# A change to a kernel

A Trainium2 kernel in raw Bass. Each change is traced through the code before it is run; then its result is given, and at the end why.

## The inputs

From the reference program:

~~~python
D_MODEL = 1024
BATCH = 1
SEQ = 512
DEPTH = 2
RG_WIDTH = D_MODEL // 2
RG_BLOCKS = 8
RG_BLOCK = RG_WIDTH // RG_BLOCKS
CONV_WIDTH = 4
RG_C = 8.0
GLA_HEADS = 4
GLA_VDIM = D_MODEL // 2
GLA_KDIM = GLA_VDIM // 2
GLA_HK = GLA_KDIM // GLA_HEADS
GLA_HV = GLA_VDIM // GLA_HEADS
GLA_LOWRANK = 16
GLA_GATE_TAU = 16.0
GLA_CHUNK = 64
EVEN_IN = 2 * RG_WIDTH + 2 * GLA_KDIM + 2 * GLA_VDIM + GLA_LOWRANK
MIX_WIDTH = RG_WIDTH + GLA_VDIM
FOX_HEADS = 16
FOX_HD = D_MODEL // FOX_HEADS
FOX_BLOCK = 128
ODD_IN = 4 * D_MODEL + FOX_HEADS
D_FF = 4 * D_MODEL
N_EVEN = (DEPTH + 1) // 2
N_ODD = DEPTH // 2
ALPHA = (2 * DEPTH) ** 0.25
BETA = (8 * DEPTH) ** -0.25
LN_EPS = 1e-5
RMS_EPS = 1e-6
HEAD_DIM = 64
ATTN_SCALE = HEAD_DIM ** -0.5
ROPE_THETA = 10000.0
Q_BLOCK = 128
NEG_INF = -1e30
NORM_EPS = 1e-6
A_HEADS = D_MODEL // (4 * HEAD_DIM)
A_KV_HEADS = max(1, A_HEADS // 2)
A_WINDOW = 128
B_HEADS = D_MODEL // (4 * HEAD_DIM)
B_KV_HEADS = 1
CMP_STRIDE = 16
SLC_LEN = 64
def setup_inputs(seed=0):
    out = dict(first_inputs(seed))
    for name, value in second_inputs(seed + 1).items():
        if name != "x":
            out[name + "_2"] = value
    return out
def setup_inputs(seed=0):
    import zlib
    import numpy as np
    out = dict(_drawn_inputs(seed))
    spreads = {}
    factors = {'ev_conv_b': 3.51,
     'ev_rg_ba': 54.325,
     'ev_rg_bx': 37.568,
     'ev_gla_w_up': 3.088,
     'ev_gla_b_up': 8.0,
     'ev_gla_norm_g': 6.621,
     'od_b_f': 37.488,
     'od_q_norm_g': 8.0,
     'od_k_norm_g': 8.0,
     'mlp_b1': 3.945,
     'mlp_b2': 2.772,
     'ada_b_2': 3.769,
     'attn_sinks_2': 8.0,
     'cmp_k_w1_2': 4.316,
     'cmp_k_w2_2': 4.387,
     'cmp_pe_k_2': 8.0,
     'cmp_pe_v_2': 8.0,
     'gdn_norm_2': 2.7}
    for name, (base, spread) in spreads.items():
        noise = np.random.default_rng([zlib.crc32(name.encode()), seed]).standard_normal(out[name].shape)
        drawn = base * np.exp(spread * noise) if base else spread * noise
        out[name] = jnp.asarray(drawn.astype(out[name].dtype))
    for name, factor in factors.items():
        out[name] = (out[name] * factor).astype(out[name].dtype)
    return out
~~~

## The kernel

This version passes the check below. Parts that the changes do not touch are left out, as marked.

~~~python
import collections
import numpy as np
import concourse.bass as bass
from concourse import mybir
from concourse.alu_op_type import AluOpType as ALU
P = 128
D = 1024
T = 512
KT = D // P
NTB = T // P
RING = 4
NSPLIT = 3
# ... lines 13 to 21 left out
ALPHA = float((2 * L1) ** 0.25)
# ... lines 23 to 33 left out
class Columns:
    def __init__(self, items):
        self.at, self.n = {}, 0
# ... lines 37 to 43 stand in the diff
VEC1 = Columns([("c", 8), ("ada_b", N_ADA), ("ln_g", 32), ("ln_b", 32), ("conv_w", 16), ("conv_b", 4),
                ("rg_ba", 4), ("rg_bx", 4), ("rg_lam", 4), ("gla_b", 2), ("gla_g", 4), ("gla_up", 256),
                ("fox_bf", 1), ("fox_qg", 1), ("fox_kg", 1), ("mlp_b1", 64), ("mlp_b2", 16), ("c2", 8),
                ("final", 8)])
VEC2 = Columns([("norm_mix", 8), ("norm_ffn", 8), ("conv_w", 48), ("gdn_norm", 1), ("sinks", 4),
                ("A_log", 4), ("dt_bias", 4), ("pe_k", 16), ("pe_v", 16)])
def constants():
    out = np.zeros((P, CONST.n), np.float32)
    def put(name, a, rows=P):
        c, w = CONST.at[name]
        out[:rows, c:c + w] = np.asarray(a, np.float32).reshape(rows, w)
    r, c = np.arange(P)[:, None], np.arange(P)[None, :]
    same = r // 64 == c // 64
# ... lines 57 to 62 stand in the diff
    rot = np.zeros((P, P))
    for h in (0, 64):
        for d in range(32):
# ... lines 66 to 118 left out
    def put(w, *keys):
        panels = panels_of(np.asarray(w))
        per = len(panels) // len(keys)
        assert per * len(keys) == len(panels), keys
        for n, key in enumerate(keys):
            data[key] = list(panels[n * per:(n + 1) * per])
# ... lines 125 to 132 left out
        for half in range(2):
# ... lines 134 to 157 left out
    for half in range(2):
# ... lines 159 to 181 left out
    for key in panel_keys():
# ... lines 183 to 211 left out
        for i, key in enumerate(panels):
# ... lines 213 to 217 left out
        for half in range(2):
# ... lines 219 to 247 left out
class Ledger:
# ... lines 249 to 255 left out
    def step(self, name, by=1):
        sem = self.sem(name)
        self.value[name] += by
        return sem, by
    def mark(self, name, *event, by=1):
        sem = self.sem(name)
        self.value[name] += by
        self.also(name, *event)
        return sem, by
    def also(self, name, *event):
        assert event not in self.made, event
        self.made[event] = (name, self.value[name])
    def last(self, name):
        return self.sem(name), self.value[name]
    def at(self, *event):
        if not self.table:
            return self.sem("unknown"), 1
        name, value = self.table[event]
        return self.sem(name), value
def build(nc, io, table):
    ev = Ledger(nc, table)
    at, mark, step, last = ev.at, ev.mark, ev.step, ev.last
    v, s, g, pe, sp = nc.vector, nc.scalar, nc.gpsimd, nc.tensor, nc.sync
    B = [nc.alloc_psum_tensor(f"bank{k}", [P, 512], F32) for k in range(8)]
    KEYS = panel_keys()
    PANELS = {}
    for n, key in enumerate(KEYS):
# ... lines 283 to 287 left out
    X = sb("residual", [P, KT, T])
# ... lines 289 to 292 left out
    M = sb("mixer_out", [P, KT, T])
    H = sb("hidden", [P, 32, T])
# ... lines 295 to 309 left out
    TMP = sb("tmp", [P, 2, T + 3])
    def const(name, rows=P):
        c, w = CONST.at[name]
        return C[0:rows, c:c + w]
    def vec1(name, a=0, b=None, rows=P):
        c, w = VEC1.at[name]
        return V1[0:rows, c + a:c + (w if b is None else b)]
    def vec2(name, a=0, b=None):
        c, w = VEC2.at[name]
        return V2[:, c + a:c + (w if b is None else b)]
# ... lines 320 to 325 stand in the diff
    chunk = lambda c: slice(c * 64, c * 64 + 64)
    r4 = lambda ap: ap.rearrange("p (b c) -> p b c", b=NTB)
    over = lambda ap: ap.rearrange("p (a c) -> p a c", a=1).broadcast_to([P, 2 * NTB, 64])
    r8 = lambda ap: ap.rearrange("p (n c) -> p n c", n=2 * NTB)
    half = lambda z: slice(64 * z, 64 * z + 64)
    wide = lambda a, n=4: H[:, a:a + n, :].rearrange("p a t -> p (a t)")
    u = lambda k: U[:, k, :]
    mix = lambda k: M[:, k, :]
# ... lines 334 to 343 left out
    def ahead(key):
        turn = split_turn[PANELS[key][-1]]
        i = turn + NSPLIT - 1
        for l in range(L2):
            if turn < hyb_turn(l):
                i = min(i, hyb_turn(l))
        return split_panels[min(i, len(split_panels) - 1)] + 1
# ... lines 351 to 418 left out
    def hyb_items():
        items = []
        add, mul, c0 = const("cmp_add"), const("cmp_mul"), CONST.at["band"][0]
# ... lines 422 to 473 left out
    def hidden_ready(event, n, k, a=0):
        return (*event, a + n - 2) if k == 0 else (*event, a + n - 1) if k == n - 1 else None
    def tensor_program():
# ... lines 477 to 480 left out
        def gemm_bank(key):
            turns.append(key)
            bank_of[key] = B[len(turns) % 2]
            if len(turns) > 2:
                pe.wait_ge(*at("evicted", turns[-3]))
            return bank_of[key]
        def gemm_late(key, order, ready):
# ... lines 488 to 490 left out
            for j in order:
                pe.wait_ge(*at(*ready(j)))
# ... lines 493 to 499 left out
        def gemm(key, x, ktiles=KT, ready=None):
            bank = gemm_bank(key)
            k = 0
            for n in PANELS[key]:
                z = split_turn[n] % NSPLIT
                pe.wait_ge(*at("low", n))
                for j in range(min(KT, ktiles - k)):
                    if ready is not None and ready(k) is not None:
                        pe.wait_ge(*at(*ready(k)))
# ... lines 509 to 516 left out
        def gemm_pair(keys, x, ready):
# ... lines 518 to 520 left out
            for k in range(KT + 2):
                for bank, n, j in zip(banks, used, (k, k - 2)):
                    if not 0 <= j < KT:
                        continue
                    if j == k:
                        pe.wait_ge(*at(*ready(k)))
# ... lines 527 to 561 left out
        def mean_of_sums(bank, event, total, tiles, ready):
            pe.wait_ge(*at("partial", *event))
            pe.matmul(bank[:, :], const("mean"), total, start=True, stop=False, skip_group_check=True)
            for z in range(2):
                pe.wait_ge(*at(*ready(KT - 2 + z)))
                ins = pe.matmul(bank[:, :], const("mean"), tiles[z], start=False, stop=z == 1, skip_group_check=True)
            ins.then_inc(*mark("tensor_means", *event, KT - 1))
# ... lines 569 to 584 stand in the diff
                    gemm_pair([("up", l, 0, 0), ("up", l, 0, 1)], u_split, lambda k: ("norm_out", "ln", i - 1, k))
                for j in range(2 if half == 0 else 0, HALF):
# ... lines 587 to 593 stand in the diff
            gemm(("zl",), u_split)
            n, = PANELS[("rg",)]
            w = take(n)
            for m in range(4):
                pe.wait_ge(*at("xr_conv", m))
                if m == 2:
                    pe.wait_ge(*at("evicted", ("xr", 1)))
# ... lines 601 to 614 left out
            pe.wait_ge(*at("evicted", ("xr", 3)))
            gemm_tok(("v",), 4, 2, 512, ("v",), B[4:8])
            for m in range(2):
                pe.wait_ge(*at("rg_gate", 1, 3))
                pe.wait_ge(*at("evicted", ("zl",)))
# ... lines 620 to 747 left out
        def hybrid(l):
# ... lines 749 to 847 left out
            for a in range(0, FF2_T, HALF):
# ... lines 849 to 855 left out
                for m in range(KT):
                    gemm(("fdown", l, a, m), h_split, tiles,
                               ready=lambda k: hidden_ready(("gup_low", l), tiles, k, a) if m == 0 else None)
            mean_square(("ffn", l))
        def mean_square(event):
            mean_of_sums(B[3], ("ms", *event), H[:, 24, :], (H[:, 30, :], H[:, 31, :]), lambda k: ("x_square", *event, k))
# ... lines 862 to 876 left out
        def delta_step(l, name, *which):
# ... lines 878 to 971 left out
            elif name == "scan":
# ... lines 973 to 982 left out
                for h in range(GH):
                    pe.matmul(bo[:, h * 64:h * 64 + 64], ST2[:, h, :], H[:, h, ck], start=(h == 0), stop=False,
                              skip_group_check=True)
            elif name == "kv":
# ... lines 987 to 994 left out
                for h in range(GH):
                    ins = pe.matmul(bo[:, h * 64:h * 64 + 64], VN[o:o + 64, h, :], qk(l, h)[o:o + 64, 64 * b:64 * b + 64], start=False,
                                    stop=True, skip_group_check=True)
# ... lines 998 to 1003 left out
        layer_norm(1)
        fox()
        project(lambda m: ("fox_out", m), 2, lambda k: ("fox_low", k))
# ... lines 1007 to 1013 stand in the diff
        prepared = 0
        def low(n):
            z = split_turn[n] % NSPLIT
            v.wait_ge(*at("high", n))
            v.tensor_tensor(WLO[:, z, :], ring[:, n % RING, :], WHI[:, z, :].bitcast(F32),
                            ALU.subtract).then_inc(*mark("weights_low", "low", n))
        def modulation(n, col):
# ... lines 1021 to 1024 left out
            v.tensor_tensor_reduce(w, w, SC[:, :], 1.0, vec1("ada_b", col, col + 1), ALU.mult, ALU.add,
                                   MODS[:, col:col + 1]).then_inc(*mark("modulations", "ada", col))
        def prepare(upto):
            nonlocal prepared
            while prepared < upto:
                n = prepared
                prepared += 1
                if KEYS[n][0] == "ada":
                    modulation(n, KEYS[n][1])
                elif n in split_turn:
                    low(n)
        def softplus_neg(sem, out, x, tmp, event):
# ... lines 1037 to 1039 left out
            v.tensor_tensor(out, tmp, out, ALU.subtract).then_inc(*mark(sem, "softplus_neg", event))
            v.wait_ge(*last(sem))
        def conv4(sem, src, tile, wcol, bias, event):
            v.tensor_scalar(tile, src[:, 0:T], wcol(0), bias, ALU.mult,
                            ALU.add if bias is not None else ALU.bypass).then_inc(*step(sem))
# ... lines 1045 to 1048 left out
        def partial_sum(sem, total, tiles, m, event):
            if 1 <= m <= KT - 3:
                if ev.value.get(sem):
                    v.wait_ge(*last(sem))
                v.tensor_tensor(total, tiles(0) if m == 1 else total, tiles(m), ALU.add).then_inc(
                    *(mark(sem, "partial", *event) if m == KT - 3 else step(sem)))
        def square_sum(event, m):
            if 1 <= m <= KT - 3:
                v.wait_ge(*at("x_square", *event, m))
            partial_sum("vector_sums", H[:, 24, :], lambda k: H[:, 24 + k, :], m, ("ms", *event))
        def residual(key, i, m, event):
            prepare(ahead(key))
            v.wait_ge(*at("evicted", key))
            v.scalar_tensor_tensor(X[:, m, :], X[:, m, :], ALPHA, TMP[:, m % 2, 0:T], ALU.mult,
                                   ALU.add).then_inc(*mark("residual", *event))
        def gated(key, m, gcol_, event):
            prepare(ahead(key))
            v.wait_ge(*at("gemm", key))
# ... lines 1067 to 1076 stand in the diff
                v.wait_ge(*last("modulations"))
                v.tensor_tensor(LNG, gcol_, mod[:, 8:16], ALU.mult).then_inc(*step("modulations"))
                v.tensor_tensor(LNS, bcol, mod[:, 8:16], ALU.mult).then_inc(*step("modulations"))
                v.wait_ge(*last("modulations"))
                v.tensor_tensor(LNS, LNS, mod[:, 0:8], ALU.add).then_inc(*mark("modulations", "ln_shift", i))
                v.tensor_scalar(RB, bcol, ALPHA, None, ALU.mult).then_inc(*mark("modulations", "res_bias", i))
                v.wait_ge(*last("modulations"))
            v.wait_ge(*at("ln_r", i))
            if mod is not None:
                norm_split(("ln", i), lambda k: LNG[:, k:k + 1], lambda k: LNS[:, k:k + 1], ln_root(i))
            if i in (1, 3):
                for k in range(KT):
                    ln_scale(i, k, gcol_)
# ... lines 1090 to 1101 stand in the diff
                    tile_low(k - 1)
# ... lines 1103 to 1109 stand in the diff
                *mark("vector_norm", *event))
        def hidden_low(at_, tmp, high, event):
            v.wait_ge(*at(*high))
            v.tensor_tensor(HSPLIT[:, 1, at_, :], tmp, HSPLIT[:, 0, at_, :].bitcast(F32), ALU.subtract).then_inc(
                *mark("vector_mlp", *event))
        def mlp(l, i, mod):
            for half in range(2):
                for j in range(HALF):
                    key = ("up", l, half, j)
                    prepare(ahead(key))
                    h = TMP[:, j % 2, 0:T]
                    v.wait_ge(*at("evicted", key))
                    v.tensor_tensor(h, h, h, ALU.mult).then_inc(*mark("vector_mlp", "up_square", l, half, j))
                    hidden_low(j, h, ("up_high", l, half, j), ("up_low", l, half, j))
                    if half == 0 and j < KT:
                        ln_scale(i - 1, j, vec1("ln_g", 8 * i - 8, 8 * i))
                if half == 0:
                    gb = COL[:, 72:80]
                    v.wait_ge(*last("modulations"))
                    v.tensor_tensor(gb, mod[:, 16:24], vec1("mlp_b2", 8 * l, 8 * l + 8), ALU.mult).then_inc(
                        *step("modulations"))
                    v.wait_ge(*last("modulations"))
                    v.tensor_tensor(gb, gb, RB, ALU.add).then_inc(*mark("modulations", "mlp_gate", l))
                for m in range(KT):
# ... lines 1134 to 1146 stand in the diff
            softplus_neg(sem, LS, vec1("rg_lam"), COL[:, 68:72], "rg_lam")
            v.tensor_scalar(LS, LS, -8.0, None, ALU.mult).then_inc(*mark(sem, "rg_log"))
            prepare(ahead(("xr", 3)))
            for m in range(4):
                v.wait_ge(*at("evicted", ("xr", m)))
                conv4(sem, TMP[:, m % 2, :], H[:, XR + m, :], lambda j: vec1("conv_w", 4 * j + m, 4 * j + m + 1),
                      vec1("conv_b", m, m + 1), ("xr_conv", m))
# ... lines 1154 to 1156 left out
            prepare(ahead(("zl",)))
# ... lines 1158 to 1161 left out
            v.tensor_scalar(r, th, -1.0, 1.0, ALU.mult, ALU.add).then_inc(*step(sem))
# ... lines 1163 to 1170 left out
            for m in range(4):
                v.tensor_tensor_scan(M[:, m, :], H[:, AT_ + m, :], H[:, IT + m, :], 0.0, ALU.mult, ALU.add).then_inc(
# ... lines 1173 to 1177 left out
            for m in range(2):
# ... lines 1179 to 1181 left out
                v.tensor_tensor_scan(bc, const("chunk_reset"), la, 0.0, ALU.mult, ALU.add).then_inc(
                    *mark(sem, "gla_cum", m))
            for m in range(2):
# ... lines 1185 to 1192 left out
                v.tensor_tensor(t3, bc3[:, :, GLA_CH - 1:GLA_CH].broadcast_to([P, 8, GLA_CH]), bc3,
                                ALU.subtract).then_inc(*mark(sem, "gla_end", m))
# ... lines 1195 to 1216 left out
            v.tensor_scalar(th, th, 0.044715, 1.0, ALU.mult, ALU.add).then_inc(*step(sem))
# ... lines 1218 to 1221 left out
            v.scalar_tensor_tensor(th, th, 1.0, yr, ALU.add, ALU.mult).then_inc(*step(sem))
            v.wait_ge(*last(sem))
            v.scalar_tensor_tensor(rgo, th, 0.5, rgo, ALU.mult, ALU.mult).then_inc(*mark(sem, "rg_mix"))
            for hp in range(2):
                for e in range(2):
                    o = H[:, OG[2 * hp + e], :]
                    v.wait_ge(*at("gla_intra", hp, e))
                    v.tensor_tensor(o, o, gla_banks(hp)[2 + e][:, :], ALU.add).then_inc(
# ... lines 1230 to 1232 left out
            for h in range(4):
                v.wait_ge(*at("gla_rms", h))
                o = H[:, OG[h], :]
                v.scalar_tensor_tensor(o, o, vec1("gla_g", h, h + 1), H[:, IT + h, :], ALU.mult, ALU.mult).then_inc(
# ... lines 1237 to 1242 left out
        def paired_attention(name, items, probs, turn_banks, slots, bias, fill, end):
            n, sem = len(items) // 2, "vector_attention"
            for d in range(slots):
                c = 8 * (d % 4)
                if d < n:
                    for z in range(2):
# ... lines 1249 to 1254 left out
                        v.tensor_tensor_reduce(probs[i % 4][:, 0:w], B[2 + z][:, 0:w], it["mask"], -1.0, it.get("least", 3.0e38),
                                               ALU.add, ALU.min, COL[:, c + z:c + z + 1]).then_inc(*mark(sem, *name, "max", i))
# ... lines 1257 to 1287 left out
        def fox():
# ... lines 1289 to 1292 left out
            v.tensor_tensor_scan(NF, const("ones", FOX_H)[:, 0:1].broadcast_to([FOX_H, T]), H[0:FOX_H, 30, :], 0.0,
                                 ALU.mult, ALU.add).then_inc(*mark(sem, "forget"))
# ... lines 1295 to 1308 left out
            def bias(i):
# ... lines 1310 to 1478 left out
        def delta_step(l, name, *which):
# ... lines 1480 to 1489 left out
            if name == "rows":
# ... lines 1491 to 1493 left out
                for b in range(NTB):
                    v.scalar_tensor_tensor(pk(e, PM)[:, 64 * b:64 * b + 64], gb_(h)[:, 256 + 64 * b:320 + 64 * b],
                                           c4(ngc)[:, b, h:h + 1], const("decay_mask"), ALU.add, ALU.add).then_inc(
# ... lines 1497 to 1506 left out
            elif name == "kk":
# ... lines 1508 to 1513 left out
                else:
# ... lines 1515 to 1517 left out
                    v.tensor_tensor(r8(U2[:, XTM, :]), over(const("ident64")), r8(U2[:, XM, :]), ALU.subtract).then_inc(
                        *mark(sem, "gdn_xtm", l, h))
                    ev.also(sem, "gdn_xtm", l, h - 1)
# ... lines 1521 to 1532 left out
            elif name == "q":
# ... lines 1534 to 1536 left out
                v.tensor_tensor(pk(e, XM), pk(e, XM), ga(h)[:, 0:256], ALU.subtract).then_inc(*mark(sem, "gdn_xm", l, h, k + 1))
                v.tensor_tensor(pk(e, XTM), pk(e, XTM), gb_(h)[:, 0:256], ALU.subtract).then_inc(
                    *mark(sem, "gdn_xtm_k", l, h, k))
            elif name == "last":
                v.wait_ge(*at("gdn_last", l, which[0]))
                for e, h in enumerate(which[0]):
                    v.tensor_tensor(pk(e, XTM), pk(e, XTM), gb_(h)[:, 0:256], ALU.subtract).then_inc(
# ... lines 1544 to 1548 left out
            elif name == "scan":
# ... lines 1550 to 1552 left out
                v.tensor_tensor(VN[o:o + 64, :, :], H[o:o + 64, UT:UT + GH, blk(b)],
                                B[0][o:o + 64, :].rearrange("p (h e) -> p h e", h=GH), ALU.subtract).then_inc(
# ... lines 1555 to 1562 left out
            elif name == "kv":
                c, = which
                if c < 7:
                    after_c = state[(c + 1) % 2]
                    v.wait_ge(*at("scan_kv", l, c))
                    v.tensor_tensor(after_c, after_c, B[1][:, :].rearrange("p (h e) -> p h e", h=GH), ALU.add).then_inc(
                        *mark(sem, "scan_state", l, c + 1))
                    v.wait_ge(*last(sem))
        v.wait_ge(*at("vec1"))
        c0 = VEC1.at["ada_b"][0]
        scales = V1[:, c0:c0 + 96].rearrange("p (s x) -> p s x", x=24)[:, :, 8:24]
        v.tensor_scalar(scales, scales, 1.0, None, ALU.add).then_inc(*step("modulations"))
        scales = V1[:, c0 + 96:c0 + 192].rearrange("p (s x) -> p s x", x=24)[:, :, 8:16]
        v.tensor_scalar(scales, scales, 1.0, None, ALU.add).then_inc(*step("modulations"))
        v.wait_ge(*last("modulations"))
        for n in range(4):
            for k in (2 * n, 2 * n + 1):
# ... lines 1580 to 1582 left out
                v.tensor_scalar(H[:, STAGE + k, :], X[:, k, :], MODS[:, 8 + k:9 + k], MODS[:, k:k + 1], ALU.mult,
                                ALU.add).then_inc(*mark("vector_start", "u_stage", k))
# ... lines 1585 to 1589 left out
        layer_norm(0, vec1("ln_g", 0, 8), vec1("ln_b", 0, 8), stage_mod(1))
        mlp(0, 1, stage_mod(1))
        layer_norm(1, vec1("ln_g", 8, 16), vec1("ln_b", 8, 16), stage_mod(2))
        fox()
        project(lambda m: ("fox_out", m), 2, stage_mod(2))
# ... lines 1595 to 1602 stand in the diff
        for k in range(KT):
            v.scalar_tensor_tensor(M[:, k, :], X[:, k, :], vec1("final", k, k + 1), R, ALU.mult, ALU.mult).then_inc(
                *mark("vector_norm", "final", k))
    def scalar_program():
# ... lines 1607 to 1613 left out
        def prepare(upto):
            nonlocal prepared
            while prepared < upto:
                n = prepared
                prepared += 1
                if n in split_turn:
                    high(n)
        def evict(key, dst, func=ACT.Copy, view=lambda z: z, **kw):
            prepare(ahead(key))
            s.wait_ge(*at("gemm", key))
            s.activation(dst, view(B_of(key)[:, :]), func, **kw).then_inc(*mark("scalar_evict", "evicted", key))
# ... lines 1625 to 1629 left out
        def input_high(k, src, ready, event):
            s.wait_ge(*at(*ready))
# ... lines 1632 to 1635 left out
        def softplus(sem, x, tmp, event):
# ... lines 1637 to 1640 left out
            s.activation(tmp, tmp, ACT.Ln, bias=1.0).then_inc(*mark(sem, "softplus", event))
        def inv_sqrt(sem, bank, eps, out, event, scale=1.0, key=None):
            s.activation(out, bank[:, :], ACT.Ln, bias=EPS[eps], scale=scale).then_inc(
                *(step(sem) if key is None else mark(sem, "evicted", key)))
            s.wait_ge(*last(sem))
            s.activation(out, out, ACT.Exp, scale=-0.5).then_inc(*mark(sem, *event))
        def residual(key, m, gcol_, bias, before):
            prepare(ahead(key))
            s.wait_ge(*at("gemm", key))
            if before is not None:
                s.wait_ge(*at(*before))
            tmp = TMP[:, m % 2, 0:T]
            if bias is None:
                s.activation(tmp, B_of(key)[:, :], ACT.Copy, scale=gcol_[:, m:m + 1]).then_inc(
                    *mark("scalar_evict", "evicted", key))
            else:
                s.activation(tmp, B_of(key)[:, :], ACT.Identity, scale=gcol_[:, m:m + 1], bias=bias[:, m:m + 1]).then_inc(
                    *mark("scalar_evict", "evicted", key))
# ... lines 1659 to 1679 stand in the diff
                s.activation(UHI[:, k, :], H[:, STAGE + k, :], ACT.Identity, bias=shift[:, k:k + 1]).then_inc(
                    *mark("scalar_norm", "norm_high", *event, k))
        def rms_norm(event, before, shift):
            s.wait_ge(*at("ms", *before, KT - 1))
            inv_sqrt("scalar_norm", B[3], 1e-6, R, ("rms_r", *event))
            if shift is not None:
                norm_high(event, shift)
        def hidden_high(at_, tmp, event):
            s.activation(HSPLIT[:, 0, at_, :], tmp, ACT.Copy).then_inc(*mark("scalar_mlp", *event))
        def mlp(l, i, mod):
            for half in range(2):
                for j in range(HALF):
# ... lines 1692 to 1695 left out
                    evict(("up", l, half, j), h, ACT.Relu, bias=vec1("mlp_b1", b1, b1 + 1))
# ... lines 1697 to 1700 left out
                for m in range(KT):
                    if half == 0:
                        residual(("down", l, 0, m), m, mod[:, 16:24], COL[:, 72:80],
# ... lines 1704 to 1709 stand in the diff
            prepare(ahead(("xr", 3)))
            s.wait_ge(*at("used", PANELS[("xr", 3)][0]))
            for m in range(4):
                s.wait_ge(*(at("conv_edge") if m < 2 else at("xr_conv", m - 2)))
                s.activation(TMP[:, m % 2, 3:3 + T], B[4 + m][:, :], ACT.Copy).then_inc(
                    *mark("scalar_evict", "evicted", ("xr", m)))
            prepare(ahead(("q", 0)))
            for half in range(2):
# ... lines 1718 to 1720 left out
                for m in range(4):
                    s.wait_ge(*at("rg_sum", half, m))
                    s.activation(H[:, (RT, IT)[half] + m, :], B[2 + m][:, :], ACT.Sigmoid,
                                 bias=vec1(("rg_ba", "rg_bx")[half], m, m + 1)).then_inc(*mark(sem, "rg_gate", half, m))
# ... lines 1725 to 1739 left out
            for m in range(2):
# ... lines 1741 to 1743 left out
                s.activation(x, B[2 + m][:, :], ACT.Identity, bias=vec1("gla_b", m, m + 1)).then_inc(*mark(sem, "gla_u", m))
# ... lines 1745 to 1762 left out
            s.wait_ge(*at("evicted", ("yr", 3)))
            s.wait_ge(*at("rg_in"))
            s.activation(th, wide(YR), ACT.Square).then_inc(*mark(sem, "yr_square"))
# ... lines 1766 to 1783 left out
            s.activation(wide(RT), wide(Q), ACT.Square).then_inc(*mark(sem, "gla_square"))
            for h in range(4):
                s.wait_ge(*at("gla_norm", h))
                inv_sqrt(sem, B[2 + h], 1e-6, H[:, IT + h, :], ("gla_rms", h), scale=1.0 / P)
            for h in range(4):
                input_high(4 + h, M[:, 4 + h, :], ("gla_mix", h), ("even_high", 4 + h))
        def paired_attention(name, items, probs, turn_banks, slots, fill, end):
            n, sem = len(items) // 2, "scalar_attention"
            for d in range(slots):
                c = 8 * (d % 4)
                if d < n:
                    for z in range(2):
# ... lines 1796 to 1798 left out
                        s.activation(p, p, ACT.Exp, bias=nm, scale=-1.0, accum_out=COL[:, c + 2 + z:c + 3 + z]).then_inc(
                            *mark(sem, *name, "exp", i))
                        if items[i].get("sink") is not None:
                            s.activation(COL[:, c + 4 + z:c + 5 + z], items[i]["sink"], ACT.Exp, bias=nm).then_inc(
# ... lines 1803 to 1813 left out
        def fox():
# ... lines 1815 to 1826 left out
            def root(hp, z):
# ... lines 1828 to 1864 left out
        def hybrid(l):
# ... lines 1866 to 1986 left out
            for a in range(0, FF2_T, HALF):
                tiles = min(HALF, FF2_T - a)
                for j in range(a, a + tiles):
# ... lines 1990 to 1994 left out
                    s.wait_ge(*at("evicted", ("gup", l, j)))
# ... lines 1996 to 2023 left out
        def delta_step(l, name, *which):
# ... lines 2025 to 2032 left out
            elif name == "tok":
# ... lines 2034 to 2036 left out
                for dst, bank, scale in ((gw(e, VBT), gb_(h), beta), (H[:, KDEC + h, :], ga(h), gle)):
                    if scale is gle:
                        s.wait_ge(*at("gdn_kbg", l, h))
                    for b in range(NTB):
                        ins = s.activation(dst[:, blk(b)], bank[:, blk(b)], ACT.Copy, scale=c4(scale)[:, b, h:h + 1])
                        ins.then_inc(*(mark(sem, "gdn_kdec", l, h) if scale is gle and b == NTB - 1 else step(sem)))
# ... lines 2043 to 2063 left out
            elif name == "kv":
# ... lines 2065 to 2068 left out
                if c in (3, 7):
                    cols = cols_half(c // 4)
                    s.wait_ge(*last(sem))
                    s.activation(U[:, 4:8, cols], M[:, 4:8, cols], ACT.Square).then_inc(*mark(sem, "gdn_square", l, c // 4))
        s.dma_start(SC[:, :], io["c"][0]).then_inc(*mark("c_landed", "c", 0, by=16))
        s.dma_start(V1[:, :], io["vec1"]).then_inc(*mark("vec1_landed", "vec1", by=16))
        for n in range(4):
            s.dma_start(X[:, 2 * n:2 * n + 2, :], io["x"][:, 2 * n:2 * n + 2, :]).then_inc(
# ... lines 2077 to 2088 left out
        layer_norm(0, vec1("ln_b", 0, 8), stage_mod(1))
        mlp(0, 1, stage_mod(1))
        layer_norm(1, vec1("ln_b", 8, 16), stage_mod(2))
# ... lines 2092 to 2096 left out
        s.activation(SC[:, :], SC[:, :], ACT.Silu).then_inc(*mark("scalar_start", "silu_c", 1))
        exp_ln_tables()
        project(lambda m: ("fox_out", m), 2, stage_mod(2), RB)
# ... lines 2100 to 2108 stand in the diff
        for n in range(4):
            s.wait_ge(*at("final", 2 * n + 1))
            s.dma_start(io["out"][:, 2 * n:2 * n + 2, :], M[:, 2 * n:2 * n + 2, :]).then_inc(
# ... lines 2112 to 2117 stand in the diff
        for hd in range(FOX_H):
            if hd >= 4:
# ... lines 2120 to 2130 stand in the diff
                sp.dma_start(PT[:, 0, 0:2 * P], io["cmp2"][l]).then_inc(*mark("cmp2_landed", "cmp2_landed", l, by=16))
            if n >= RING:
                before = KEYS[n - RING]
                if before[0] == "ada":
                    sp.wait_ge(*at("ada", before[1]))
                elif before[0] == "rg":
                    sp.wait_ge(*at("used", n - RING))
                else:
                    sp.wait_ge(*at("low", n - RING))
            sp.dma_start(ring[:, n % RING, :], io["stream"][n]).then_inc(landed[n % RING], 16)
# ... lines 2141 to 2173 left out
~~~

## The check

Each version is built for the chip and then run in the instruction-level simulator with its race detector on. The run must end, and the outputs must be finite and agree with the reference within bounds. A version can fail by a data race, a semaphore race, a deadlock, NaN or inf, wrong values, a read of memory that it has not written, or a refusal by the build. The simulator fills memory that was never written with NaN and refuses most reads of bytes that still belong to an earlier tile.

## Change 1, to the kernel above

~~~diff
--- before.py
+++ after.py
@@ -37,7 +37,7 @@
         for name, width in items:
             self.at[name] = (self.n, width)
             self.n += width
-CONST = Columns([("ident", 128), ("ones", 128), ("mean", 128), ("one64", 128), ("mean64", 128), ("tri", 128),
+CONST = Columns([("ident", 128), ("ones", 128), ("mean", 128), ("mean4", 128), ("one64", 128), ("mean64", 128), ("tri", 128),
                  ("rot", 128), ("band", 128), ("causal", 128), ("decay_mask", 64), ("ident64", 64),
                  ("levels", 6 * 64), ("gla_mask", 64), ("chunk_reset", T), ("cos", T), ("sin", T),
                  ("cmp_add", NTB * N_CMP), ("cmp_mul", NTB * N_CMP), ("eps", 3)])
@@ -57,6 +57,7 @@
     put("ident", r == c)
     put("ones", np.ones((P, P)))
     put("mean", np.full((P, P), 1.0 / D))
+    put("mean4", np.full((P, P), 2.0 / D))
     put("one64", same)
     put("mean64", same / 64.0)
     put("tri", same & (r <= c))
@@ -320,6 +321,8 @@
     ident, ones = const("ident"), const("ones")
     EPS = {1e-5: const("eps")[:, 0:1], 1e-6: const("eps")[:, 1:2]}
     R = TMP[:, 0, 0:T]
+    LN_SUM, LN_SQUARES, LN_LAST, LN_REST, LN_VAR = M[:, 0, :], M[:, 1, :], M[:, 2, :], M[:, 3, :], M[:, 4, :]
+    ln_square_tile = lambda k: LN_LAST if k == KT - 1 else M[:, 1 + k, :]
     ln_root = lambda i: M[:, 7, :] if i in (0, 2) else R
     LNG, LNS, RB = (COL[:, 88 + 8 * z:96 + 8 * z] for z in range(3))
     blk = lambda b: slice(b * P, b * P + P)
@@ -569,16 +572,26 @@
         def mean_step(bank, src, k, event):
             ins = pe.matmul(bank[:, :], const("mean"), src, start=(k == 0), stop=(k == KT - 1), skip_group_check=True)
             ins.then_inc(*mark("tensor_means", *event, k))
+        def ln_shift(i):
+            pe.wait_ge(*at("ln_sum4", i))
+            ins = pe.matmul(B[2][:, :], const("mean4"), LN_SUM, start=True, stop=True)
+            ins.then_inc(*mark("tensor_means", "ln_s", i))
         def layer_norm(i):
-            for k in range(KT):
-                pe.wait_ge(*at("ln_square", i, k))
-                mean_step(B[3], M[:, k, :], k, ("ln_var", i))
-        def ln_mean(i):
-            mean_of_sums(B[2], ("ln_mean", i), M[:, 0, :], (X[:, KT - 2, :], X[:, KT - 1, :]), lambda k: ("res", i, k))
+            pe.wait_ge(*at("ln_part", i))
+            pe.matmul(B[2][:, :], const("mean"), LN_SUM, start=True, stop=False, skip_group_check=True)
+            pe.wait_ge(*at("res", i, KT - 1))
+            ins = pe.matmul(B[2][:, :], const("mean"), X[:, KT - 1, :], start=False, stop=True, skip_group_check=True)
+            ins.then_inc(*mark("tensor_means", "ln_mean", i))
+            pe.wait_ge(*at("ln_sumsq", i))
+            pe.matmul(B[3][:, :], const("mean"), LN_SQUARES, start=True, stop=False, skip_group_check=True)
+            pe.wait_ge(*at("ln_square", i, KT - 1))
+            ins = pe.matmul(B[3][:, :], const("mean"), LN_LAST, start=False, stop=True, skip_group_check=True)
+            ins.then_inc(*mark("tensor_means", "ln_var", i))
         def project(key, i, ready):
             for m in range(KT):
                 gemm(key(m), u_split, ready=ready if m == 0 else None)
-            ln_mean(i)
+                if m == 4:
+                    ln_shift(i)
         def mlp(l, i):
             for half in range(2):
                 if half == 0:
@@ -587,7 +600,8 @@
                     gemm(("up", l, half, j), u_split)
                 for m in range(KT):
                     gemm(("down", l, half, m), h_split, HALF, ready=lambda k: hidden_ready(("up_low", l, half), HALF, k) if m == 0 else None)
-            ln_mean(i)
+                    if half and m == 4:
+                        ln_shift(i)
         def even():
             gemm_four("xr")
             gemm(("q", 0), u_split)
@@ -1007,7 +1021,9 @@
         layer_norm(2)
         mlp(1, 3)
         layer_norm(3)
-        mean_square(("in", 0))
+        for k in range(KT):
+            pe.wait_ge(*at("x_square", "in", 0, k))
+            mean_step(B[3], H[:, 24 + k, :], k, ("ms", "in", 0))
         for l in range(L2):
             hybrid(l)
     def vector_program():
@@ -1067,10 +1083,39 @@
             v.scalar_tensor_tensor(X[:, m, :], B_of(key)[:, :], gcol_[:, m:m + 1], X[:, m, :], ALU.mult,
                                    ALU.add).then_inc(*mark("residual", "evicted", key))
             ev.also("residual", *event)
+        def ln_sum4(i, m):
+            if 1 <= m <= 3:
+                v.wait_ge(*at("res", i, m))
+                v.tensor_tensor(LN_SUM, X[:, 0, :] if m == 1 else LN_SUM, X[:, m, :], ALU.add).then_inc(
+                    *(mark("residual", "ln_sum4", i) if m == 3 else step("residual")))
+        def ln_shift(i, m, alpha):
+            if m == 4:
+                v.wait_ge(*at("ln_s", i))
+                for k in range(5, KT):
+                    if alpha is None:
+                        v.wait_ge(*at("half_res", i, k))
+                        v.tensor_tensor(X[:, k, :], X[:, k, :], B[2][:, :], ALU.subtract).then_inc(
+                            *mark("vector_norm", "ln_pre", i, k))
+                    else:
+                        v.scalar_tensor_tensor(X[:, k, :], X[:, k, :], alpha, B[2][:, :], ALU.mult, ALU.subtract).then_inc(
+                            *mark("vector_norm", "ln_pre", i, k))
+                for k in range(5):
+                    v.wait_ge(*at("res", i, k))
+                    v.tensor_tensor(X[:, k, :], X[:, k, :], B[2][:, :], ALU.subtract).then_inc(
+                        *mark("vector_norm", "ln_shifted", i, k))
+            elif m in (5, 6):
+                v.wait_ge(*at("res", i, m))
+                v.wait_ge(*(at("ln_shifted", i, 4) if m == 5 else last("ln_parts")))
+                v.tensor_tensor(LN_SUM, X[:, 4, :] if m == 5 else LN_SUM, X[:, m, :], ALU.add).then_inc(
+                    *(mark("ln_parts", "ln_part", i) if m == 6 else step("ln_parts")))
         def layer_norm(i, gcol_, bcol, mod):
-            v.wait_ge(*at("ln_mean", i, KT - 1))
+            v.wait_ge(*at("ln_mean", i))
+            v.wait_ge(*at("ln_rest", i))
             for k in range(KT):
-                v.wait_ge(*at("res", i, k))
+                if k == 3:
+                    v.wait_ge(*at("ln_var", i))
+                    v.tensor_tensor(LN_VAR, B[3][:, :], LN_REST, ALU.subtract).then_inc(*mark("vector_norm", "ln_v", i))
+                v.wait_ge(*(at("ln_shifted", i, k) if k < 5 else at("res", i, k)))
                 v.tensor_tensor(X[:, k, :], X[:, k, :], B[2][:, :], ALU.subtract).then_inc(
                     *mark("vector_norm", "ln_centre", i, k))
             if mod is not None:
@@ -1090,12 +1135,14 @@
         def ln_scale(i, k, gcol_):
             v.scalar_tensor_tensor(X[:, k, :], X[:, k, :], gcol_[:, k:k + 1], ln_root(i), ALU.mult, ALU.mult).then_inc(
                 *mark("vector_norm", "ln_norm", i, k))
-        def norm_split(event, gain, shift, root):
+        def norm_split(event, gain, shift, root, ready=None):
             def tile_low(k):
                 v.wait_ge(*at("norm_high", *event, k))
                 v.scalar_tensor_tensor(ULO[:, k, :], H[:, STAGE + k, :], shift(k), UHI[:, k, :].bitcast(F32), ALU.add,
                                        ALU.subtract).then_inc(*mark("vector_norm", "norm_out", *event, k))
             for k in range(KT):
+                if ready is not None:
+                    v.wait_ge(*at(*ready, k))
                 v.scalar_tensor_tensor(H[:, STAGE + k, :], X[:, k, :], gain(k), root, ALU.mult, ALU.mult).then_inc(
                     *mark("vector_norm", "norm_scaled", *event, k))
                 if k:
@@ -1103,7 +1150,8 @@
             tile_low(KT - 1)
         def rms_norm(event, gain, shift):
             v.wait_ge(*at("rms_r", *event))
-            norm_split(event, lambda k: gain[:, k:k + 1], lambda k: shift[:, k:k + 1], R)
+            norm_split(event, lambda k: gain[:, k:k + 1], lambda k: shift[:, k:k + 1], R,
+                       ("ln_x", 3) if event == ("mix", 0) else None)
         def input_low(k, src, high, event):
             v.wait_ge(*at(*high))
             v.tensor_tensor(ULO[:, k, :], src, UHI[:, k, :].bitcast(F32), ALU.subtract).then_inc(
@@ -1134,13 +1182,22 @@
                     if half == 0:
                         residual(("down", l, 0, m), i, m, ("half_res", i, m))
                     else:
-                        v.wait_ge(*at("half_res", i, m))
+                        v.wait_ge(*(at("half_res", i, m) if m < 5 else at("ln_pre", i, m)))
                         gated(("down", l, 1, m), m, mod[:, 16:24], ("res", i, m))
-                        partial_sum("residual", M[:, 0, :], lambda k: X[:, k, :], m, ("ln_mean", i))
+                        ln_sum4(i, m)
+                        ln_shift(i, m, None)
         def project(key, i, mod):
             for m in range(KT):
-                residual(key(m), i, m, ("res", i, m))
-                partial_sum("residual", M[:, 0, :], lambda k: X[:, k, :], m, ("ln_mean", i))
+                if m < 5:
+                    residual(key(m), i, m, ("res", i, m))
+                else:
+                    prepare(ahead(key(m)))
+                    v.wait_ge(*at("evicted", key(m)))
+                    v.wait_ge(*at("ln_pre", i, m))
+                    v.tensor_tensor(X[:, m, :], X[:, m, :], TMP[:, m % 2, 0:T], ALU.add).then_inc(
+                        *mark("residual", "res", i, m))
+                ln_sum4(i, m)
+                ln_shift(i, m, ALPHA)
         def even():
             sem = "vector_even"
             v.memset(TMP[:, :, 0:3], 0.0).then_inc(*mark(sem, "conv_edge"))
@@ -1595,8 +1652,6 @@
         layer_norm(2, vec1("ln_g", 16, 24), vec1("ln_b", 16, 24), stage_mod(3))
         mlp(1, 3, stage_mod(3))
         layer_norm(3, vec1("ln_g", 24, 32), vec1("ln_b", 24, 32), None)
-        for m in range(KT):
-            square_sum(("in", 0), m)
         for l in range(L2):
             hybrid(l)
         v.wait_ge(*at("rms_r", "final"))
@@ -1659,21 +1714,35 @@
         def project(key, i, mod, bias):
             s.wait_ge(*at("ada", 24 * i + 23))
             for m in range(KT):
+                if m == KT - 1:
+                    ln_square(i, 6)
                 residual(key(m), m, mod[:, 16:24], bias, ("res", i, m - 2) if m > 1 else None)
+                if m == 5:
+                    for k in range(5):
+                        ln_square(i, k)
+                if m == 6:
+                    ln_square(i, 5)
+        def ln_square(i, k):
+            s.wait_ge(*(at("ln_shifted", i, k) if k < 5 else at("res", i, k)))
+            if k == KT - 1:
+                s.wait_ge(*at("ln_added", i, 1))
+            s.activation(ln_square_tile(k), X[:, k, :], ACT.Square).then_inc(*mark("scalar_norm", "ln_square", i, k))
         def layer_norm(i, bcol, mod):
             sem = "scalar_norm"
-            for k in range(KT):
-                s.wait_ge(*at("ln_centre", i, k))
-                s.activation(M[:, k, :], X[:, k, :], ACT.Square).then_inc(*mark(sem, "ln_square", i, k))
-            s.wait_ge(*at("ln_var", i, KT - 1))
-            inv_sqrt(sem, B[3], 1e-5, ln_root(i), ("ln_r", i))
+            ln_square(i, KT - 1)
+            s.wait_ge(*at("ln_mean", i))
+            s.wait_ge(*at("ln_added", i, 2))
+            s.activation(LN_REST, B[2][:, :], ACT.Square).then_inc(*mark(sem, "ln_rest", i))
+            s.wait_ge(*at("ln_v", i))
+            inv_sqrt(sem, LN_VAR, 1e-5, ln_root(i), ("ln_r", i))
             if mod is not None:
                 s.wait_ge(*at("ln_shift", i))
                 norm_high(("ln", i), LNS)
                 return
             for k in range(KT):
                 s.wait_ge(*at("ln_norm", i, k))
-                s.activation(X[:, k, :], X[:, k, :], ACT.Identity, bias=bcol[:, k:k + 1]).then_inc(*mark(sem, "ln_x", i, k))
+                s.activation(H[:, 24 + k, :], X[:, k, :], ACT.Square, bias=bcol[:, k:k + 1]).then_inc(
+                    *mark(sem, "x_square", "in", 0, k))
         def norm_high(event, shift):
             for k in range(KT):
                 s.wait_ge(*at("norm_scaled", *event, k))
@@ -1704,6 +1773,8 @@
                                  ("half_res", i, m - 2) if m > 1 else ("up_low", l, 0, HALF - 2 + m))
                     else:
                         prepare(ahead(("down", l, 1, m)))
+                        for k in {5: range(5), 6: (5,), 7: (6,)}.get(m, ()):
+                            ln_square(i, k)
         def even():
             sem = "scalar_even"
             softplus(sem, vec1("rg_lam"), COL[:, 68:72], "rg_lam")
@@ -2100,9 +2171,6 @@
         layer_norm(2, vec1("ln_b", 16, 24), stage_mod(3))
         mlp(1, 3, stage_mod(3))
         layer_norm(3, vec1("ln_b", 24, 32), None)
-        for m in range(KT):
-            s.wait_ge(*at("ln_x", 3, m))
-            s.activation(H[:, 24 + m, :], X[:, m, :], ACT.Square).then_inc(*mark("scalar_norm", "x_square", "in", 0, m))
         for l in range(L2):
             hybrid(l)
         rms_norm(("final",), ("ffn", L2 - 1), None)
@@ -2112,6 +2180,17 @@
                 *mark("stored", "stored", n, by=16))
         s.wait_ge(*at("stored", 3))
     def gpsimd_program():
+        def ln_squares(i):
+            g.wait_ge(*at("ln_square", i, 0))
+            for k in range(1, KT - 1):
+                g.wait_ge(*at("ln_square", i, k))
+                if k > 1:
+                    g.wait_ge(*at("ln_added", i, k - 1))
+                g.tensor_tensor(LN_SQUARES, LN_SQUARES, ln_square_tile(k), ALU.add).then_inc(
+                    *mark("gpsimd_sums", "ln_added", i, k))
+            ev.also("gpsimd_sums", "ln_sumsq", i)
+        ln_squares(0)
+        ln_squares(1)
         g.wait_ge(*at("forget"))
         g.dma_start(io["forget"], NF).then_inc(*mark("forget_stored", "forget_stored", by=16))
         g.wait_ge(*at("forget_stored"))
@@ -2120,11 +2199,17 @@
                 g.wait_ge(*at("fox", "max", 8 * ((hd - 4) // 2) + 6 + hd % 2))
             g.dma_start(fox_bias(hd), io["forget"][hd:hd + 1, :].broadcast_to([P, T])).then_inc(
                 *mark(f"bias_landed_{hd % 4}", "bias_landed", hd, by=16))
+        ln_squares(2)
+        ln_squares(3)
+        for k in range(KT):
+            g.wait_ge(*at("x_square", "in", 0, k))
+            g.tensor_tensor(X[:, k, :], X[:, k, :], vec1("ln_b", 24 + k, 25 + k).broadcast_to([P, T]), ALU.add).then_inc(
+                *mark("gpsimd_sums", "ln_x", 3, k))
     def sync_program():
         for n, key in enumerate(KEYS):
             if key[0] == "kc":
                 l = key[1]
-                sp.wait_ge(*(at("hyb_low", l - 1, 7) if l else at("ln_var", 3, KT - 1)))
+                sp.wait_ge(*(at("hyb_low", l - 1, 7) if l else at("ln_v", 3)))
                 sp.dma_start(CMPM, io["cmp"][l, 0, 0:2].rearrange("n p c -> p n c")).then_inc(
                     *mark("cmp_first_landed", "cmp_landed", l, 0, 0, by=16))
                 sp.wait_ge(*(at("hyb", l - 1, "product", 31) if l else at("fox", "product", 31)))
~~~

### Trace

1. Hunks in order.
- `CONST` gains `mean4` (128 columns, 512 bytes per partition), filled with 2/D.
- Names over M tiles: sum M0, squares M1, last M2, rest M3, var M4. `ln_square_tile(k)` is M[1+k], with k=7 at M2.
- PE: `ln_shift` into B[2] after gemm m=4; `layer_norm` forms the mean in B[2] and squares in B[3]; `ms in 0` becomes eight mean steps in B[3].
- Vector: `ln_sum4`, `ln_shift`, new centring and `ln_v`; `norm_split` gains `ready`; mlp half 1 and project rearranged; input square sums removed.
- Scalar: squares interleaved into project and mlp, `ln_rest`, root from LN_VAR, `x_square` with bias.
- GpSimd: sums of squares, and X plus ln_b at the end. Sync: the first `kc` load waits `ln_v`.

2. Arithmetic of the shift. s = (2/1024)·sum over 4 tiles × 128 = the mean of 512 elements. All eight tiles lose s: 0..4 through `ln_shifted`, 5..7 through `ln_pre`. Tiles 0..3 then sum to zero down the partitions. Does the mean lack tiles? `ln_part` is X4+X5+X6 and PE adds X7 with 1/D; tiles 0..3 contribute 0, so B[2] is the true mean of the shifted data. Variance is B[3] minus Square(B[2]), with the squares taken before centring. The eps and exponent chain follows. For project, `X*alpha - s` and then `+ TMP` equals alpha·X + TMP − s. The values agree.

3. Vector chain, m=1: waits `res` 1, writes M0 = X0+X1. m=2 waits `res` 2, counted on `residual` after that step, so M0 has landed. m=3 marks `ln_sum4`. m=4 waits `ln_s`, so PE has read M0 and B[2] is written. m=5 waits `res` 5 and `ln_shifted` 4, then writes M0; m=6 waits `last("ln_parts")`. PE overwrites B[2] only after `ln_part`, behind `ln_shifted` 4, which counts after all `ln_pre`. No open read of B[2] remains. Before `ln_s`, B[2] belonged to the earlier phase; its readers precede the u_split writes which PE waited on for gemm 0.

4. Tile reuse in M. k=0 writes M1, k=3 M4, k=6 M7, k=7 M2. M2 was tile 1, read by GpSimd in add 1, and `at("ln_added", i, 1)` is awaited. LN_REST is M3, tile 2's home, and `ln_added` 2 is awaited. LN_VAR is M4: `ln_v` waits `ln_var`, which waits `ln_sumsq` = add 6. The root in M7 follows `ln_v`. In mlp, root 0 in M7 is read by `ln_scale` in half 0; square 6 overwrites it only after the wait on `ln_shifted`, a later value of `vector_norm`. The squares of LN 1 over M1 come behind LN 0's `ln_v`. These orders hold.

5. GpSimd. Add k=1 waits squares 0 and 1; k=2..6 wait the previous add. Operands are all SBUF fp32; `vec1(...).broadcast_to([P, T])` is a step-0 read in SBUF. No PSUM is touched, which that engine could not reach.

6. X hazards. Squares read X[k] on scalar while vector centres. Vector waits `ln_rest`, which counts on `scalar_norm` after square 7, so all eight reads are finished. PE's read of X7 is closed by `ln_mean`. Centring k<5 awaits `ln_shifted`, k≥5 `res`.

7. Deadlock, project. Vector m=3 needs eviction 3, given by scalar m=3. PE after gemm 4 waits `ln_sum4`, satisfied. Scalar at m=5 evicts 5, then waits `ln_shifted` 0..4; vector needs only eviction 4 and `ln_s`. PE gemm 5 needs its weights low, prepared at m=3 or 4 by `turn + NSPLIT - 1`. Scalar m=6 evicts 6 needing `res` 4, then waits `res` 5; m=7 waits `res` 6, whose eviction is done, and scalar's prepare for key 6 was done inside residual 6. No cycle.

8. Deadlock, mlp half 1, two panels per key if HALF is 16. Scalar m=5 prepares to the second panel of key 6, needing key 5's first panel used; vector at m=4 prepared it low. Then it waits `ln_shifted`, which depends on gemm 4 and `ln_sum4`. m=7 prepares, then waits `res` 6, with key 6's gemm independent of it. The last square needs `ln_added` 1, free by then. GpSimd does LN 0 and 1 before `forget`, and 2 and 3 after the bias DMAs, which fox itself demands. The order matches.

9. Input of the hybrid. Scalar squares X+ln_b into H24+k and marks `x_square`; PE steps k=0..7 and the last marks ("ms","in",0,7), the name awaited by `rms_norm` if `before` is ("in",0). B[3]'s last reader, `ln_v`, precedes `ln_norm` and so the first step. GpSimd adds the bias to X after the square read it. Vector waits `ln_x` 3,k in `norm_split` when the event is ("mix", 0). The call in `hybrid` is left out; a different name there would leave the bias unordered. H24..31 were freed by the down gemms, behind `ln_mean`.

10. Sync. The CMPM load now waits `ln_v`. At that moment M0..M3 are dead, but LN_VAR (M4) is still to be read by `inv_sqrt`. Does CMPM lie over M4? Its definition is left out. If it covers M0..M3 the wait suffices; over M4 it would be a race. The printed lines do not settle it. R for LN 3 is in TMP.

11. Operands. The new vector ops have at most one PSUM input each (B[2] or B[3]), fp32, with SBUF outputs. Banks B[0]/B[1] carry the gemms, so reads of B[2] share no bank with the gemms' writes. `start=True, stop=True` on B[2] opens and closes its own group, then the mean opens another; B[3] likewise. Growth of 512 bytes: the total cannot be formed.

12. Names. `ln_s` is distinct from the existing `ln_shift` event. `ln_mean` now has no KT-1, and its printed waiters use the new form. The removed partial for ("ms","in",0) had its waiter in `mean_square`, also replaced.

13. Weighing: no printed fault. The riskiest new access is the CMPM load beside LN_VAR, whose extent is not printed; next is the GpSimd bias on X, closed by `v.wait_ge(*at(*ready, k))`. The forecast is a pass, with a data race as the main alternative.

Verdict before the run: it passes the check (chance of passing: 77 in 100).

### Result

The version failed with a data race.

~~~text
RaceCondition: Single-core race (core 0)
READ(residual) without proper synchronization with prior op WRITE(residual) which is DVE instruction #1329, but this READ is only synchronized with DVE instructions through #1328.
Prior Instruction I-17223 : DVE TensorTensor wait:S[vector_norm]>=154 out=[dt.float32@residual_set+1536:[[4096, 128], [1, 512]]] in=[dt.float32@residual_set+1536:[[4096, 128], [1, 512]], dt.float32@bank2_set:[[512, 128], [1, 512]]] op=AluOpType.subtract  update:S[vector_norm]++1
Current Instruction I-17236 : DVE TensorScalarPtr out=[dt.float32@residual_set+1536:[[4096, 128], [1, 512]]] in=[dt.float32@residual_set+1536:[[4096, 128], [1, 512]], dt.float32@vectors1_set+227:[[657, 128], [1, 1]], dt.float32@tmp_set:[[1030, 128], [1, 512]]] op0=AluOpType.mult reverse0=False op1=AluOpType.mult reverse1=False apply_transpose=False is_tensor_scalar_addr=False is_scalar_tensor_tensor=True is_tensor_tensor_scan=False negate_second_output=False  update:S[vector_norm]++1
~~~

## Trying a fix

The message pairs DVE #1329, the centring subtract on X[:, 3, :] (residual_set+1536), with the later `ln_scale` of the same tile, which multiplies by a column of vectors1 and by R in tmp. That is LN 3, the only one whose `mod` is None. Scalar's squares formerly waited every `ln_centre`, so `ln_r` covered all centrings. The change takes squares before centring, and `ln_r` now descends from `ln_v`, issued before centring 3: coverage ends at #1328. Tiles 3 to 7 are exposed. With `mod`, `norm_split` reaches tile 3 only after `tile_low` waits that follow `norm_scaled` 0, hence all centrings. A repair must wait for centring 7 before the gains; one wait beside `ln_r` covers all five tiles.

~~~diff
--- before.py
+++ after.py
@@ -1128,4 +1128,5 @@
                 v.wait_ge(*last("modulations"))
             v.wait_ge(*at("ln_r", i))
+            v.wait_ge(*at("ln_centre", i, KT - 1))
             if mod is not None:
                 norm_split(("ln", i), lambda k: LNG[:, k:k + 1], lambda k: LNS[:, k:k + 1], ln_root(i))
~~~

The last centring's count on `vector_norm` includes every earlier centring, so `ln_scale` 3 to 7 reads finished tiles. The awaited subtracts stand earlier in the same queue, so no cycle arises, and no space is added. What remains is code after the stop: the GpSimd bias, and the name that the left-out hybrid passes to `rms_norm`. A pass is likelier than a second race. Chance of passing: 80 in 100.

The patched version passed the check.

The run confirms that the added wait removes the reported race and that nothing behind it fails the check; the patched version was not run on a chip. It cures the fault with a real completion wait. It orders somewhat more than needed: gains 0 to 2 of norm 3 now also wait for centrings 3 to 7, and norms 0 to 2, already ordered, wait too. So the try's "must wait for centring 7 before the gains" is too strict: each gain from 3 to 7 needs only the completion of its own tile's centring.

## Why change 1 failed

The rule, from the message and the Trainium skill's VectorE page, is that queue order does not order a same-engine read after write. The old order came from `s.wait_ge(*at("ln_centre", i, k))`, carried back to vector through `ln_r`. That page measured one intervening DVE op removing the stale read. Here seven intervene, so by that measurement a stale read on a chip is unlikely, but a measurement is no guarantee of order, and the wait is what gives one. A chip run of this kernel: not run.

The trace in hindsight. Step 6 went wrong. It closed X with "Squares read X[k] on scalar while vector centres" and "Centring k<5 awaits `ln_shifted`, k≥5 `res`", which covers other engines' reads and the centring's own inputs. Nobody asked what orders vector's next read of X after the centring; completion was assumed from issue order.

The printed code showed it: in the failing version no printed waiter of `ln_centre` remains, and after `ln_r` with `mod` None the next instructions are `ln_scale(i, k, gcol_)`, with no wait of their own.

Step 12 checked renamed waits but not this removed one, and step 9 began the last norm only at scalar's `ln_norm` wait. Step 13's "no printed fault" is therefore false. Step 10 worried about CMPM over LN_VAR; the patched version keeps that order, and the race detector reported nothing there, though the place of CMPM is in lines left out.

To carry over. When a change makes another engine stop waiting on an event, check whether that wait carried, through a round trip, the producer engine's own read-after-write order, and try the path with the fewest waits (here `mod` None).
